# HGRN and gMLP mixing, top-two routed experts, gated convolution, dilated attention

A Trainium2 kernel in Tile, and a series of changes to it. Each change is traced through the code, then its result is given.

The residual stream `h` stays in SBUF for 512 tokens while three phases add to it: an HGRN and gMLP mixer, a routed expert layer, and a gated convolution followed by dilated attention. Large tiles share the 21 slots of tag `"w"`; `pump` loads weights ahead of use, gated by the counters `live` and `wlive`, and `get` or `moe_get` loads whatever is still missing. Dense products split each operand into a high and a low F32R part and run three TensorE passes into PSUM, and ScalarE and VectorE evacuate the banks. In the expert phase `gather` builds one-hot columns from slot codes, `pair` runs two experts of 64 slots each, and `combine` scatters the weighted outputs back into `h`; choices beyond 64 per expert go through `more(j)` inside runtime `tc.If` blocks. Tile inserts the semaphores between readers and writers, and a tile keeps its slot from its first write until its last access is done.

## The inputs

The reference program's inputs, by name, type and shape:

~~~text
x: float32 [1, 512, 1024]
norm1_gain: float32 [1, 1024]
w_in: float32 [1, 1024, 3072]
gmlp_v_gain: float32 [1, 512]
gmlp_w_s: float32 [1, 4, 128, 128]
gmlp_b_s: float32 [1, 4, 128]
hgrn_lower_bounds: float32 [2, 512]
hgrn_out_gain: float32 [1, 512]
w_out: float32 [1, 1024, 1024]
norm2_gain: float32 [1, 1024]
w_group_router: float32 [1, 1024, 4]
b_group_router: float32 [1, 4]
w_expert_router: float32 [1, 1024, 32]
b_expert_router: float32 [1, 32]
w_gate: float32 [1, 32, 1024, 512]
w_up: float32 [1, 32, 1024, 512]
w_down: float32 [1, 32, 512, 1024]
final_gain: float32 [1024]
c_2: float32 [1, 1024]
norm_g_2: float32 [2, 1024]
w_mod_2: float32 [2, 1024, 3072]
b_mod_2: float32 [2, 3072]
conv_w_in_2: float32 [1, 1024, 4096]
conv_k_2: float32 [1, 3, 1024]
conv_w_out_2: float32 [1, 1024, 1024]
dil_w_in_2: float32 [1, 1024, 8192]
dil_w_out_2: float32 [1, 1024, 1024]
swa_w_in_2: float32 [0, 1024, 2560]
swa_sink_2: float32 [0, 16]
swa_w_out_2: float32 [0, 1024, 1024]
diff_w_in_2: float32 [0, 1024, 4096]
diff_lambda_2: float32 [0, 4, 64]
diff_subln_g_2: float32 [0, 128]
diff_w_out_2: float32 [0, 1024, 1024]
final_g_2: float32 [1024]
~~~

## The kernel

This version passes the check below. Parts that the changes do not touch are left out, as marked.

~~~python
from collections import deque
from functools import partial
from contextlib import ExitStack
import concourse.bass as bass
import concourse.tile as tile
from concourse import mybir
from concourse._compat import with_exitstack
F32 = mybir.dt.float32
F32R = mybir.dt.float32r
BF = mybir.dt.bfloat16
I32 = mybir.dt.int32
AF = mybir.ActivationFunctionType
OP = mybir.AluOpType
AX = mybir.AxisListType
PSUM = bass.MemoryType.PSUM
S, D = 512, 1024
KT = D // 128
NT = S // 128
NE, NG, EPG = 32, 4, 8
CAP = 64
NEXTRA = 8
NPAIR = NE // 2
HEADS = 8
EPS = 1e-6
BIG = 1.0e6
NEG = -1.0e30
SLOTS = 21
# ... lines 28 to 36 left out
):
    nc = tc.nc
    V, A, P, T = nc.vector, nc.scalar, nc.gpsimd, nc.tensor
    dbg = dbg or {}
    cp = ctx.enter_context(tc.tile_pool(name="const", bufs=1))
    wp = ctx.enter_context(tc.tile_pool(name="big", bufs=SLOTS))
    sp = ctx.enter_context(tc.tile_pool(name="small", bufs=2))
    pp = ctx.enter_context(tc.tile_pool(name="psum", bufs=8, space=PSUM))
    ctx.enter_context(tc.manual_schedule())
    live = [0]
    def W(shape, dt=F32, name="w"):
        live[0] += 1
        return wp.tile(shape, dt, tag="w", name=name)
    def free(*ts):
        live[0] -= len(ts)
    def bank(shape=(128, 512), name="ps"):
        return pp.tile(list(shape), F32, tag="b", name=name)
    def mm(o, l, r, start, stop):
        T.matmul(o, l, r, start=start, stop=stop)
    specs = []
    loaded, parts, wlive = {}, {}, [0]
    at = {"load": 0, "split": 0, "taken": 0, "reserve": 2, "ahead": 2, "depth": 2, "most": SLOTS}
    def want(src, shape, cut=True):
        specs.append((src, shape, cut))
        return len(specs) - 1
    def emit_load():
        j = at["load"]
        src, shape, _ = specs[j]
        loaded[j] = W(shape, name="ld")
        wlive[0] += 0 if specs[j][2] else 1
        nc.sync.dma_start(loaded[j], src)
        at["load"] = j + 1
    def emit_split(cuts=1):
        j = at["split"]
        while at["load"] <= j:
            emit_load()
        _, shape, cut = specs[j]
        at["split"] = j + 1
        if cut:
            raw = loaded.pop(j)
            hi = W(shape, F32R, name="hi")
            lo = W(shape, F32R, name="lo")
            parts[j] = (hi, lo)
            n = shape[1] // cuts
            for a in range(cuts):
                r = slice(a * n, (a + 1) * n)
                A.activation(hi[:, r], raw[:, r], AF.Copy)
                V.tensor_tensor(lo[:, r], raw[:, r], hi[:, r].bitcast(F32), op=OP.subtract)
                if a == cuts - 1:
                    free(raw)
                yield
    def pump():
        while (at["load"] < len(specs) and at["load"] - at["split"] < at["depth"]
               and live[0] < SLOTS - at["reserve"] and wlive[0] < at["most"]):
            emit_load()
    def presplit():
        j = at["split"]
        if j < at["load"] and j < at["taken"] + at["ahead"] and live[0] < SLOTS - 1 and specs[j][2]:
            for _ in emit_split():
                pass
    def get(j):
        while at["split"] <= j:
            for _ in emit_split():
                pass
        at["taken"] = j + 1
        return parts.pop(j) if specs[j][2] else loaded.pop(j)
    side, back = deque(), deque()
    def step(queue):
        while queue:
            try:
                next(queue[0])
                return
            except StopIteration:
                queue.popleft()
    def drain(queue=side):
        while queue:
            step(queue)
    def feat_spec(src, c0):
        return want(src[:, c0:c0 + 256].rearrange("(k p) f -> p k f", p=128), [128, 8, 256])
    def tok_spec(src, c0, order=(0, 1)):
        return [want(src[a * 512:(a + 1) * 512, c0:c0 + 512].rearrange("(k p) f -> p k f", p=128),
                     [128, 4, 512]) for a in order]
    xr = x[0].rearrange("(t p) d -> p t d", p=128)
    h = cp.tile([128, NT, D], F32, name="h")
# ... lines 121 to 129 left out
    for t in range(NT):
        nc.sync.dma_start(h[:, t, :], xr[:, t, :])
        if t == 0:
            nc.sync.dma_start(g1[:, 0, :], norm1_gain[0:1, :].to_broadcast([128, D]))
            emit_load()
    ident = cp.tile([128, 128], F32, name="ident")
    ones = cp.tile([128, 128], F32, name="ones")
    jp = cp.tile([128, 128], F32, name="jp")
    P.iota(jp, pattern=[[1, 128]], base=0, channel_multiplier=-1, allow_small_or_imprecise_dtypes=True)
    V.tensor_scalar(ident, jp, 0.0, None, op0=OP.is_equal)
    mhalf = cp.tile([128, 8], F32, name="mhalf")
    V.memset(mhalf, -0.5)
    def rstd(out, ss, n, eps, w):
        P.tensor_scalar(out, ss, 1.0 / n, eps, op0=OP.mult, op1=OP.add)
        P.tensor_tensor(out, out, mhalf[:, :w], op=OP.pow)
    class Split:
        def __init__(self):
            self.t = {}
        def quad(self, a):
            if a not in self.t:
                self.t[a] = [W([128, 4, 512], F32R, name=n) for n in ("ah", "al")]
            return self.t[a]
        def __getitem__(self, k):
            hi, lo = self.quad(k // 4)
            return hi[:, k % 4, :], lo[:, k % 4, :]
        def free(self):
            for t in self.t.values():
                free(*t)
    def sumsq(t, src, out, junk):
        if t % 4 == 2:
            V.scalar_tensor_tensor(junk[:, 1, :], src, 1.0, src, op0=OP.mult, op1=OP.mult, accum_out=out)
        else:
            A.activation(junk[:, 0, :], src, AF.Square, accum_out=out)
    def turn_split(dst, half, t, src):
        pt = bank()
        c = slice(t * 128, (t + 1) * 128)
        for k in range(4):
            T.transpose(pt[:, k * 128:(k + 1) * 128], src[:, k * 128:(k + 1) * 128], ident)
        p3 = pt.rearrange("p (k s) -> p k s", k=4)
        hi, lo = dst.quad(half)
        A.activation(hi[:, :, c], p3, AF.Copy)
        V.tensor_tensor(lo[:, :, c], p3, hi[:, :, c].bitcast(F32), op=OP.subtract)
    LB, NB2, BS, NGC, BM, CK, CC = 0, 8, 16, 20, 36, 84, 108
    NROW = 116
    rows = cp.tile([NROW, 128], F32, name="rows")
    cols = cp.tile([128, NROW], F32, name="cols")
    ph = ExitStack()
    hp_ = ph.enter_context(tc.tile_pool(name="phase1", bufs=1))
    smask = hp_.tile([128, 512], F32, name="smask")
    cm_f = hp_.tile([128, 128], F32, name="cm_f")
    cmask = hp_.tile([128, 128], I32, name="cmask")
    sv = hp_.tile([128, 4, 2, 4], F32, name="sv")
    so = hp_.tile([128, 4, 4, 2], F32, name="so")
    dec = hp_.tile([128, 4, 8], F32, name="dec")
    lbt = hp_.tile([128, 6, 4], F32, name="lbt")
    lb, oml = lbt[:, 0, :], lbt[:, 1, :]
    RUN = 6
    def run_group(ps, terms, first=True, last=True):
        terms = list(terms)
        for n, (l, r) in enumerate(terms):
            mm(ps, l, r, first and n == 0, last and n == len(terms) - 1)
            if n % RUN == RUN - 1:
                yield
    def passes(pairs):
        for lh, ll, rh, rl in pairs:
            yield lh, rh
            yield lh, rl
            yield ll, rh
    def feat_job(j, act, evac, m0):
        hi, lo = get(j)
        for m in range(2):
            ps = bank()
            c = slice(m * 128, (m + 1) * 128)
            yield from run_group(ps, passes(
                (hi[:, k, c], lo[:, k, c], *act[k]) for k in range(KT)))
            evac(m0 + m, ps)
        free(hi, lo)
    def half_pass(ps, w, act, t, a, first, last):
        c = slice(t * 128, (t + 1) * 128)
        return run_group(ps, passes(
            (act[4 * a + k][0][:, c], act[4 * a + k][1][:, c], w[0][:, k, :], w[1][:, k, :])
            for k in range(4)), first, last)
    def tok_job(js, act, evac, order=(0, 1)):
        ps = {}
        for n, a in enumerate(order):
            w = get(js[n])
            for t in range(NT):
                if n == 0:
                    ps[t] = bank()
                yield from half_pass(ps[t], w, act, t, a, n == 0, n == 1)
                if n == 1:
                    evac(t, ps[t])
            free(*w)
    def tile_job(js, act, evac, order=(0, 1)):
        wts = [get(j) for j in js]
        for t in range(NT):
            ps = bank()
            for n, a in enumerate(order):
                yield from half_pass(ps, wts[n], act, t, a, n == 0, n == 1)
            evac(t, ps)
        free(*[b for w in wts for b in w])
    def drive(gen, every=2, back_every=2):
        n = 0
        for _ in gen:
            n += 1
            pump()
            presplit()
            if n % every == 0:
                step(side)
            if n % back_every == 0:
                step(back)
    mods = {}
    def mod_task(l, eng):
        acc = W([128, 2, D], name="acc")
        m = cp.tile([128, 24], F32, name=f"mod{l}")
        wms = deque()
        todo = [(part, n) for part in range(3) for n in range(4)]
        def load(part, n):
            wm = W([128, 2, D], name="wm")
            eng.dma_start(wm, w_mod_2[l, n * 256:(n + 1) * 256, part * D:(part + 1) * D]
                          .rearrange("(k p) f -> p k f", p=128))
            wms.append(wm)
        load(*todo[0])
        for i, (part, n) in enumerate(todo):
            if i + 1 < len(todo):
                load(*todo[i + 1])
            yield
# ... lines 257 to 280 left out
    def gate_rows(l, gb):
        for a in range(2):
            pt = bank()
            for k in range(4):
                T.transpose(pt[:, k * 128:(k + 1) * 128], mods[l][2][:, 4 * a + k:4 * a + k + 1].to_broadcast([128, 128]), ident)
            A.activation(gb[:, a * 512:(a + 1) * 512], pt, AF.Copy)
    cs = cp.tile([128, 8], F32, name="cs")
    xs = [W([128, 2, D], name="xs") for _ in range(2)]
    junk = W([128, 2, D], name="junk")
    ss1 = cp.tile([128, 8], F32, name="ss1")
    nT = Split()
    def norm1(t):
        x_t = xs[t // 2][:, t % 2, :]
        sumsq(t, h[:, t, :], ss1[:, t:t + 1], junk)
        rstd(ss1[:, 4 + t:5 + t], ss1[:, t:t + 1], D, EPS, 1)
        V.scalar_tensor_tensor(x_t, h[:, t, :], ss1[:, 4 + t:5 + t], g1[:, 0, :], op0=OP.mult, op1=OP.mult)
    def turn1(t):
        for half in range(2):
            turn_split(nT, half, t, xs[t // 2][:, t % 2, half * 512:(half + 1) * 512])
# ... lines 300 to 358 left out
    IV = W([128, 4, 512], name="iv")
    def ev_i(t, ps):
        A.activation(IV[:, t, :], ps, AF.Copy)
# ... lines 362 to 364 left out
    HA, HB = {}, {}
    HO = W([128, 4, 512], name="ho")
    def ev_f(m, ps):
        F, K = HA[m // 2][:, m % 2, :], HA[m // 2][:, 2 + m % 2, :]
        A.activation(F, ps, AF.Sigmoid)
        V.tensor_scalar(F, F, oml[:, m:m + 1], lb[:, m:m + 1], op0=OP.mult, op1=OP.add)
        V.tensor_scalar(K, F, -1.0, 1.0, op0=OP.mult, op1=OP.add)
    def ev_q(m, ps):
        Q = HB[m // 2][:, m % 2, :]
        A.activation(Q, ps, AF.Sigmoid)
        V.tensor_tensor(Q, ps, Q, op=OP.mult)
    def ch(ap):
        return ap.rearrange("p (c s) -> p c s", s=64)
    hgrn_done = []
    def hgrn(a):
# ... lines 380 to 405 left out
        SC, KDT = ([hd[:, i + l, :] for l in range(2)] for i in (0, 2))
        ST = W([128, 2, 8, 128], name="st")
# ... lines 408 to 439 left out
        for l in range(2):
# ... lines 441 to 455 left out
            sq = sp.tile([128, 512], F32, name="sq", tag="sq")
# ... lines 457 to 469 left out
    GV = W([128, 4, 512], name="gv")
    def ev_v(t, ps):
        gv = GV[:, t, :]
        A.activation(gv, ps, AF.Gelu)
        sq = sp.tile([128, 512], F32, name="sq", tag="sq")
        A.activation(sq, gv, AF.Square)
        V.tensor_reduce(sv[:, t, 0, :], sq.rearrange("p (g e) -> p g e", e=128), axis=AX.X, op=OP.add)
        rstd(sv[:, t, 1, :], sv[:, t, 0, :], 128, EPS, 4)
        g3 = gv.rearrange("p (g e) -> p g e", e=128)
        V.tensor_tensor(g3, g3, sv[:, t, 1, :, None].to_broadcast([128, 4, 128]), op=OP.mult)
        V.tensor_tensor(gv, gv, rowg[:, 0, :], op=OP.mult)
    drive(tok_job(j_v, nT, ev_v), every=1)
    MX = W([128, 4, 512], name="mx")
    def gmlp_mix():
        for n in range(4):
            pm = bank()
            for g in range(4):
                c = slice(g * 128, (g + 1) * 128)
                mm(pm[:, c], wsT[:, g, :], GV[:, n, c], True, True)
            V.tensor_tensor(MX[:, n, :].rearrange("p (g e) -> p g e", e=128),
                            pm.rearrange("p (g e) -> p g e", e=128),
                            cols[:, BS:BS + 4, None].to_broadcast([128, 4, 128]), op=OP.add)
            yield
        free(GV)
    side.append(gmlp_mix())
    cT = Split()
    def ev_g(t, ps):
        while len(hgrn_done) < 2:
            step(side)
        sg = sp.tile([128, 512], F32, name="sg", tag="sg")
        A.activation(sg, ps, AF.Sigmoid)
        V.tensor_tensor(sg, sg, ps, op=OP.mult)
        V.tensor_tensor(sg, sg, rowg[:, 1, :], op=OP.mult)
        V.tensor_tensor(HO[:, t, :], HO[:, t, :], sg, op=OP.mult)
    drive(tok_job(j_g, nT, ev_g))
    free(IV)
    def cat_b():
        yield
        yield
        for t in range(NT):
            turn_split(cT, 1, t, HO[:, t, :])
            yield
        free(HO)
    side.append(cat_b())
    def cat_a(t):
        yield
        turn_split(cT, 0, t, MX[:, t, :])
        yield
    def ev_u(t, ps):
        gu = sp.tile([128, 512], F32, name="gu", tag="sg")
        A.activation(gu, ps, AF.Gelu)
        V.tensor_tensor(MX[:, t, :], MX[:, t, :], gu, op=OP.mult)
        side.append(cat_a(t))
    drive(tok_job(j_u, nT, ev_u), every=1)
    nT.free()
    free(rowg)
    jg, ju, jd = {}, {}, {}
    for p in range(NPAIR):
        for d, w in ((jg, w_gate), (ju, w_up)):
            for a in range(2):
                for e in (2 * p, 2 * p + 1):
                    d[e, a] = want(w[0, e, a * 512:(a + 1) * 512, :].rearrange("(k q) f -> q k f", q=128),
                                   [128, 4, 512], False)
        for a in range(2):
            for e in (2 * p, 2 * p + 1):
                jd[e, a] = want(w_down[0, e, :, a * 512:(a + 1) * 512].rearrange("(k q) f -> q k f", q=128),
                                [128, 4, 512], False)
    def moe_get(j):
        at["split"] = at["taken"] = j + 1
        while at["load"] <= j:
            emit_load()
        return loaded.pop(j)
    ph.close()
    ph = ExitStack()
    rp = ph.enter_context(tc.tile_pool(name="phase2", bufs=1))
    def small(shape, name, dt=F32):
        return rp.tile(shape, dt, name=name)
    wr = small([128, KT, NG + NE], "wr", F32)
    rbias = small([128, NG + NE], "rbias", F32)
    io32 = small([128, NT, NE], "io32", F32)
    P.iota(io32, pattern=[[0, NT], [1, NE]], base=0, channel_multiplier=0, allow_small_or_imprecise_dtypes=True)
    io100 = small([128, NT, NE], "io100", F32)
    V.tensor_scalar(io100, io32, -100.0, None, op0=OP.add)
    io256 = small([128, 256], "io256", F32)
    P.iota(io256, pattern=[[1, 256]], base=0, channel_multiplier=0, allow_small_or_imprecise_dtypes=True)
    pcol = small([128, NPAIR + NEXTRA], "pcol", F32)
    P.iota(pcol, pattern=[[128, NPAIR + NEXTRA]], base=0, channel_multiplier=1, allow_small_or_imprecise_dtypes=True)
    ones_b = small([128, 128], "ones_b", BF)
    V.tensor_copy(ones_b, ones)
    tri_b = small([128, 128], "tri_b", BF)
    V.tensor_scalar(tri_b, jp, 0.0, None, op0=OP.is_gt)
    P.dma_start(wr[:, :, 0:NG], w_group_router[0].rearrange("(k p) g -> p k g", p=128))
    P.dma_start(wr[:, :, NG:], w_expert_router[0].rearrange("(k p) g -> p k g", p=128))
    P.dma_start(rbias[:, 0:NG], b_group_router[0:1, :].to_broadcast([128, NG]))
    P.dma_start(rbias[:, NG:], b_expert_router[0:1, :].to_broadcast([128, NE]))
    n2c = cols[:, NB2:NB2 + 8]
    V.tensor_tensor(wr, wr, n2c[:, :, None].to_broadcast([128, KT, NG + NE]), op=OP.mult)
    hH = [W([128, 2, D], F32R, name="hH") for _ in range(2)]
    hL = [W([128, 2, D], F32R, name="hL") for _ in range(2)]
    ss2 = small([128, 3, NT], "ss2")
    lg = small([128, NT, NG + NE], "lg")
    def route_half(t, a):
        c = slice(a * 512, (a + 1) * 512)
        sq = sp.tile([128, 512], F32, name="sq", tag="sq")
# ... lines 574 to 577 left out
        nr = sp.tile([128, 4, 128], F32, name="nr", tag="sg")
# ... lines 579 to 587 left out
        if a == 0:
            V.tensor_copy(lg[:, t, :], pl[:, :NG + NE])
        else:
            V.tensor_tensor(lg[:, t, :], lg[:, t, :], pl[:, :NG + NE], op=OP.add)
            V.scalar_tensor_tensor(lg[:, t, :], lg[:, t, :], r, rbias, op0=OP.mult, op1=OP.add)
            split_in(t)
        yield
    def split_in(t):
        r = ss2[:, 2, t:t + 1]
        H = hH[t // 2][:, t % 2, :]
        A.activation(H, h[:, t, :], AF.Copy, scale=r)
        V.scalar_tensor_tensor(hL[t // 2][:, t % 2, :], h[:, t, :], r, H.bitcast(F32), op0=OP.mult, op1=OP.subtract)
    def ev_o(a):
        def ev(t, ps):
            c = slice(a * 512, (a + 1) * 512)
            V.tensor_tensor(h[:, t, c], h[:, t, c], ps, op=OP.add)
            side.append(route_half(t, a))
        return ev
    at["depth"], at["reserve"], at["most"] = 30, 4, 8
    drive(tok_job(j_o[0], cT, ev_o(0), (1, 0)), every=1)
    drain(back)
    free(MX)
    at["reserve"] = 2
    drive(tile_job(j_o[1], cT, ev_o(1), (1, 0)), every=1)
    cT.free()
    if "h1" in dbg:
        nc.sync.dma_start(dbg["h1"].rearrange("(t p) d -> p t d", p=128), h)
    at["reserve"], at["most"] = 0, 14
    pump()
    drain()
    def bc(ap, shape):
        return ap.to_broadcast(shape)
    gl = lg[:, :, 0:NG]
    el = lg[:, :, NG:]
# ... lines 622 to 627 left out
    mb = small([128, NT, NE], "mb", BF)
    def first_max(src, n, io, m, idx, oh, tmp):
        V.tensor_reduce(m, src, axis=AX.X, op=OP.max)
        V.tensor_tensor(tmp, src, bc(m[:, :, None], [128, NT, n]), op=OP.is_equal)
        V.scalar_tensor_tensor(tmp, tmp, -100.0, io, op0=OP.mult, op1=OP.add)
        V.tensor_reduce(idx, tmp, axis=AX.X, op=OP.min)
        V.tensor_tensor(oh, io100, bc(idx[:, :, None], [128, NT, n]), op=OP.is_equal) if n == NE else \
            V.tensor_tensor(oh, io100[:, :, :NG], bc(idx[:, :, None], [128, NT, n]), op=OP.is_equal)
    first_max(gl, NG, io32[:, :, :NG], gm, gi, ga, gb)
    V.tensor_tensor(gb, gl, bc(gm[:, :, None], [128, NT, NG]), op=OP.subtract)
    A.activation(gb, gb, AF.Exp)
    V.tensor_scalar(ga, ga, -NEG, NEG, op0=OP.mult, op1=OP.add)
# ... lines 640 to 648 left out
    for t in range(NT):
        c = slice(t * NE, (t + 1) * NE)
        for u in range(t + 1):
            mm(pr[:, c], ones_b if u < t else tri_b, mb[:, u, :], u == 0, u == t)
    c = slice(NT * NE, (NT + 1) * NE)
    for u in range(NT):
        mm(pr[:, c], ones_b, mb[:, u, :], u == 0, u == NT - 1)
    rk = small([128, 2, NT], "rk")
    cnt = small([128, NE], "cnt")
    for c in range(2):
        V.tensor_tensor(eb, pr[:, :NT * NE].rearrange("p (t e) -> p t e", e=NE), on1[c], op=OP.mult)
        V.tensor_reduce(rk[:, c, :], eb, axis=AX.X, op=OP.add)
    V.tensor_copy(cnt, pr[:, NT * NE:(NT + 1) * NE])
    sl, ov = small([128, 2, NT], "sl"), small([128, 2, NT], "ov")
    V.tensor_scalar(sl, ii, float(CAP), 100.0 * CAP, op0=OP.mult, op1=OP.add)
    V.tensor_tensor(sl, sl, rk, op=OP.add)
    V.tensor_scalar(ov, rk, float(CAP), BIG, op0=OP.is_ge, op1=OP.mult)
    V.tensor_tensor(sl, sl, ov, op=OP.add)
    V.tensor_reduce(gs, gb, axis=AX.X, op=OP.add)
    V.tensor_tensor(tq, mx[:, 1, :], mx[:, 0, :], op=OP.subtract)
    A.activation(w2, tq, AF.Exp)
    V.tensor_scalar(w1, w2, 1.0, None, op0=OP.add)
    V.tensor_tensor(w1, w1, gs, op=OP.mult)
    V.reciprocal(w1, w1)
    V.tensor_tensor(w2, w2, w1, op=OP.mult)
    RW = W([128, 4, 512], name="RW")
    def rows_of(n, src):
        pt = bank()
        for t in range(NT):
            T.transpose(pt[:, t * 128:(t + 1) * 128], bc(src[:, t:t + 1], [128, 128]), ident)
        if n % 2:
            A.activation(RW[:, n, :], pt, AF.Copy)
        else:
            V.tensor_copy(RW[:, n, :], pt)
    for n, src in enumerate((sl[:, 0, :], sl[:, 1, :], w1, w2)):
        rows_of(n, src)
    at["reserve"], at["most"] = 0, 12
    pump()
    XT, OT, OHT = {}, {}, {}
    wsl = small([128, 2, NPAIR + NEXTRA], "wsl")
    s256 = small([128, 2, NT], "s256")
    def gather(q, codes=None):
        V.tensor_scalar(s256, sl if codes is None else codes, -256.0 * q, None, op0=OP.add)
        og = W([128, 2, NT, 256], F32R, name="og")
        ohr = og[:, 0]
        for t in range(NT):
            V.tensor_scalar(og[:, 1, t, :], io256, s256[:, 0, t:t + 1], None, op0=OP.is_equal)
            V.scalar_tensor_tensor(ohr[:, t, :], io256, s256[:, 1, t:t + 1], og[:, 1, t, :].bitcast(F32),
                                   op0=OP.is_equal, op1=OP.add)
        XT[q] = W([128, KT, 256], name="XT")
        for k in range(KT):
            px = bank()
            n = 0
            for t in range(NT):
                for src in (hH, hL):
                    mm(px[:, :256], src[t // 2][:, t % 2, k * 128:(k + 1) * 128], ohr[:, t, :], n == 0, n == 7)
                    n += 1
            A.activation(XT[q][:, k, :], px[:, :256], AF.Copy, scale=n2c[:, k:k + 1])
        free(og)
    def two_half(ps, lhs, ws, n):
        for k in range(n):
            for e in range(2):
                mm(ps[64 * e:64 * e + 64], lhs(e, k), ws[e, k // 4][:, k % 4, :], k == 0, k == n - 1)
    def pair(p, fetch, between, last=False, drop=False):
        X = XT[p // 2]
        off = (p % 2) * 128
        ms = W([128, 4, 512], name="ms")
        sil, ht = ms[:, 0, :], ms[:, 1, :]
        tmp = sp.tile([128, 512], F32, name="tmp", tag="sq")
        oht = sp.tile([128, 512], F32R, name="oht", tag="sg")
        pc = pcol[:, p:p + 1]
        V.tensor_scalar(tmp, RW[:, 0, :], pc, None, op0=OP.is_equal)
        V.scalar_tensor_tensor(oht, RW[:, 1, :], pc, tmp, op0=OP.is_equal, op1=OP.add)
        for c in range(2):
            V.scalar_tensor_tensor(tmp, RW[:, c, :], pc, RW[:, 2 + c, :], op0=OP.is_equal, op1=OP.mult,
                                   accum_out=wsl[:, c, p:p + 1])
        V.tensor_tensor(wsl[:, 0, p:p + 1], wsl[:, 0, p:p + 1], wsl[:, 1, p:p + 1], op=OP.add)
        def wfree(ws):
            wlive[0] -= len(ws)
            free(*ws.values())
            ws.clear()
            pump()
        pg, pu = bank(), bank()
        for n, ps in enumerate((pg, pu)):
            for a in range(2):
                ws = {(e, 0): fetch(n, e, a) for e in range(2)}
                for k in range(4):
                    for e in range(2):
                        mm(ps[64 * e:64 * e + 64], X[:, 4 * a + k, off + 64 * e:off + 64 * e + 64],
                           ws[e, 0][:, k, :], a + k == 0, 4 * a + k == 7)
                wfree(ws)
        if drop:
            free(X)
        A.activation(sil, pg, AF.Silu)
        V.tensor_tensor(sil, sil, pu, op=OP.mult)
        between()
        pt = bank()
        for k in range(4):
            T.transpose(pt[:, k * 128:(k + 1) * 128], sil[:, k * 128:(k + 1) * 128], ident)
        A.activation(ht, pt, AF.Copy)
        free(ms)
        O = W([128, 2, D], F32R, name="O")
        OT[p] = (O[:, 0, :], O[:, 1, :], O)
        OHT[p] = oht
        for a in range(2):
            po = bank()
            c = slice(a * 512, (a + 1) * 512)
            ws = {(e, 0): fetch(2, e, a) for e in range(2)}
            two_half(po, lambda e, k: ht[:, k * 128 + 64 * e:k * 128 + 64 * e + 64], ws, 4)
            wfree(ws)
            A.activation(OT[p][0][:, c], po, AF.Copy, scale=wsl[:, 0, p:p + 1])
            V.scalar_tensor_tensor(OT[p][1][:, c], po, wsl[:, 0, p:p + 1], O[:, 0, c].bitcast(F32),
                                   op0=OP.mult, op1=OP.subtract)
            if last:
                combine(p, (a,))
    def combine(p, halves=(0, 1)):
        for t in range(NT):
            for a in halves:
                c = slice(a * 512, (a + 1) * 512)
                pb = bank()
                for n in range(2):
                    mm(pb, OHT[p][:, t * 128:(t + 1) * 128], OT[p][n][:, c], n == 0, n == 1)
                V.tensor_tensor(h[:, t, c], h[:, t, c], pb, op=OP.add)
        if halves[-1] == 1:
            free(OT[p][2])
    def static(p):
        return lambda n, e, a: moe_get(jd[2 * p + e, a] if n == 2 else (jg, ju)[n][2 * p + e, a])
    xb, xe = small([128, 4, NE], "xb"), small([1, 16, NE], "xe")
    xi, xj = small([1, 17], "xi", I32), small([1, 16], "xj")
    xbas = small([128, 2, NT], "xbas")
    def count_more():
        V.tensor_scalar(xb[:, 0, :], cnt, float(CAP), None, op0=OP.is_gt)
        for n in range(2, S // CAP):
            V.scalar_tensor_tensor(xb[:, 0, :], cnt, float(CAP * n), xb[:, 0, :], op0=OP.is_gt, op1=OP.add)
        V.tensor_tensor_scan(xb[:, 1, :], ones[:, :NE], xb[:, 0, :], 0.0, op0=OP.mult, op1=OP.add)
        V.tensor_tensor(xb[:, 2, :], xb[:, 1, :], xb[:, 0, :], op=OP.subtract)
        V.tensor_tensor(xe, xb[0:1, 1:2, :].to_broadcast([1, 16, NE]), io256[0:1, 0:16, None].to_broadcast([1, 16, NE]),
                        op=OP.is_le)
        V.tensor_reduce(xj, xe, axis=AX.X, op=OP.add)
        V.tensor_scalar(xi[:, 0:16], xj, float(NE - 1), None, op0=OP.min)
        V.tensor_copy(xi[:, 16:17], xb[0:1, 1, NE - 1:NE])
        return nc.values_load(xi[0:1, 16:17], min_val=0, max_val=16)
    def dynamic(j):
        ex = [nc.sync.value_load(xi[0:1, 2 * j + e:2 * j + e + 1], min_val=0, max_val=NE - 1) for e in range(2)]
        def fetch(n, e, a):
            t = W([128, 4, 512], name="wx")
            wlive[0] += 1
            src = (w_gate, w_up, w_down)[n][0, bass.ds(ex[e], 1)]
            src = src[:, :, a * 512:(a + 1) * 512] if n == 2 else src[:, a * 512:(a + 1) * 512, :]
            nc.sync.dma_start(t, src.rearrange("o (k q) f -> q (o k) f", q=128))
            return t
        return fetch
    def more_codes():
        for c in range(2):
            V.tensor_tensor(eb, on1[c], xb[:, 2:3, :].to_broadcast([128, NT, NE]), op=OP.mult)
            V.tensor_reduce(xbas[:, c, :], eb, axis=AX.X, op=OP.add)
        V.tensor_scalar(xbas, xbas, float(CAP), CAP * (NE - 1.0), op0=OP.mult, op1=OP.add)
        V.tensor_tensor(xbas, xbas, rk, op=OP.add)
        V.tensor_scalar(ov, rk, float(CAP), -BIG, op0=OP.is_lt, op1=OP.mult)
        V.tensor_tensor(xbas, xbas, ov, op=OP.add)
        for c in range(2):
            rows_of(c, xbas[:, c, :])
    def more(j):
        gather(NPAIR // 2 + j // 2, xbas)
        pair(NPAIR + j, dynamic(j), lambda: None, True, True)
    gather(0)
    n_more = None
    for p in range(NPAIR):
        def between():
            if p:
                combine(p - 1)
            if p % 2 and p < NPAIR - 1:
                gather(p // 2 + 1)
        pair(p, static(p), between, p == NPAIR - 1, p % 2)
        at["most"] = 10
        if p == 0:
            n_more = count_more()
    at["most"] = 0
    with tc.If(n_more > 0):
        more_codes()
        more(0)
    with tc.If(n_more > 2):
        for j in range(1, NEXTRA):
            with tc.If(n_more > 2 * j):
                more(j)
    at["most"] = 10
    free(*hL, *hH, RW)
    ph.close()
    ph = ctx.enter_context(ExitStack())
    rp = ph.enter_context(tc.tile_pool(name="phase3", bufs=1))
    if "h2" in dbg:
        nc.sync.dma_start(dbg["h2"].rearrange("(t p) d -> p t d", p=128), h)
    def load_row(src):
        t = W([128, 2, D], name="row")
        nc.scalar.dma_start(t[:, 0, :], src.to_broadcast([128, D]))
        return t
    ci = conv_w_in_2[0]
    j_c = [[feat_spec(ci, g * D + 256 * j) for g in (1, 2, 0, 3)] for j in range(4)]
    j_co = [tok_spec(conv_w_out_2[0], 512 * a) for a in range(2)]
    di = dil_w_in_2[0]
    j_d = [[feat_spec(di, g * D + 256 * hp) for g in (3, 4, 5, 0, 1, 2, 6, 7)] for hp in range(4)]
    j_do = [tok_spec(dil_w_out_2[0], 512 * a) for a in range(2)]
    def norm_part(t, xs2, junk, ss, fg=None):
        c = h[:, t, :]
        if fg is not None:
            sumsq(t, c, ss[:, 0, t:t + 1], junk)
            rstd(ss[:, 1, t:t + 1], ss[:, 0, t:t + 1], D, EPS, 1)
            V.scalar_tensor_tensor(c, c, ss[:, 1, t:t + 1], fg[:, 0, :], op0=OP.mult, op1=OP.mult)
        sumsq(t + 1, c, ss[:, 2, t:t + 1], junk)
        rstd(ss[:, 3, t:t + 1], ss[:, 2, t:t + 1], D, EPS, 1)
        V.tensor_scalar(xs2[t // 2][:, t % 2, :], c, ss[:, 3, t:t + 1], None, op0=OP.mult)
    def norm_evac(l, banks, dst, order=False):
        sh, sc, _ = mods[l]
        for k in range(KT):
            val = sp.tile([128, 512], F32, name="sq", tag="sq")
            src, out_ = banks[k], val
            if order:
                src = src.rearrange("p (i c) -> p c i", c=4)
                out_ = val.rearrange("p (c i) -> p c i", c=4)
            hi, lo = dst[k]
            A.activation(out_, src, AF.Identity, bias=sh[:, k:k + 1], scale=sc[:, k:k + 1])
            if k % 2:
                A.activation(hi, val, AF.Copy)
            else:
                V.tensor_copy(hi, val)
            V.tensor_tensor(lo, val, hi.bitcast(F32), op=OP.subtract)
    def transposes(t, xs2, banks, ks):
        for k in ks:
            T.transpose(banks[k][:, t * 128:(t + 1) * 128], xs2[t // 2][:, t % 2, k * 128:(k + 1) * 128], ident)
    at.update(ahead=2, depth=2, reserve=2, most=SLOTS)
    pump()
    fg = load_row(final_gain[None, :])
    xs = [W([128, 2, D], name="xs") for _ in range(2)]
    junk = W([128, 2, D], name="junk")
    ssx = rp.tile([128, 4, NT], F32, name="ssx")
    banks = [bank(name="tb") for _ in range(KT)]
    for t in range(NT):
        norm_part(t, xs, junk, ssx, fg)
        transposes(t, xs, banks, range(KT))
    if "x2" in dbg:
        nc.sync.dma_start(dbg["x2"].rearrange("(t p) d -> p t d", p=128), h)
    free(*xs, junk, fg)
    hT = Split()
    norm_evac(0, banks, hT)
    yT = Split()
    back.append(mod_task(1, P))
    consts2 = {}
    def mask_task():
        rope = rp.tile([128, 4, 512], F32, name="rope")
# ... lines 898 to 900 left out
        for c in range(4):
            md = sp.tile([128, 512], F32, name="md", tag="sg")
            P.iota(md.rearrange("p (c j) -> p c j", c=4), pattern=[[-1, 4], [-4, 128]], base=c,
                   channel_multiplier=4, allow_small_or_imprecise_dtypes=True)
            V.tensor_tensor(md, md, md, op=OP.mult)
            V.tensor_scalar(msk[:, c, :], md, 4096.0, NEG, op0=OP.is_gt, op1=OP.mult)
            yield
        m2k = rp.tile([128, 256], F32, name="m2k")
        V.tensor_tensor(m2k[:, 0:128], jp, jp, op=OP.mult)
        V.tensor_scalar(m2k[:, 0:128], m2k[:, 0:128], 4096.0, NEG, op0=OP.is_gt, op1=OP.mult)
        md = sp.tile([128, 512], F32, name="md", tag="sg")
        mi = md[:, 0:128].bitcast(I32)
        V.tensor_scalar(mi, jp, 0.25, None, op0=OP.mult)
        V.tensor_scalar(md[:, 128:256], mi, 4.0, None, op0=OP.mult)
        V.tensor_tensor(md[:, 128:256], md[:, 128:256], jp, op=OP.is_equal)
        V.tensor_scalar(m2k[:, 128:256], md[:, 128:256], -NEG, NEG, op0=OP.mult, op1=OP.add)
        consts2["m"] = (rope, msk, m2k)
        yield
    back.append(mask_task())
    CV = {}
    def ev_conv(j, g):
        def ev(m, ps):
            if g == 0 and m == 0:
                CV[j] = W([128, 2, 2, 512], name="cv")
            k = 2 * j + m
# ... lines 926 to 934 left out
            elif g == 2:
                V.tensor_tensor(cv, ps, cv, op=OP.mult)
            else:
                A.activation(t, ps, AF.Silu)
                V.tensor_tensor(cv, cv, t, op=OP.mult)
                hi, lo = yT[k]
                A.activation(hi, cv, AF.Copy)
                V.tensor_tensor(lo, cv, hi.bitcast(F32), op=OP.subtract)
                if m == 1:
                    free(CV[j])
        return ev
    for j in range(4):
        for g in range(4):
# ... lines 948 to 950 left out
    def gated(l, gb):
        gate_rows(l, gb)
        def add(t, a, ps):
            c = slice(a * 512, (a + 1) * 512)
            tm = sp.tile([128, 512], F32, name="sg", tag="sg")
            V.tensor_tensor(tm, ps, gb[:, c], op=OP.mult)
            V.tensor_tensor(h[:, t, c], h[:, t, c], tm, op=OP.add)
        return add
    xs = [W([128, 2, D], name="xs") for _ in range(2)]
    junk = W([128, 2, D], name="junk")
    gb0 = W([128, 2, D], name="gb")
    add0 = gated(0, gb0[:, 0, :])
    def ev_co(a, t, ps):
        add0(t, a, ps)
        if a == 1:
            norm_part(t, xs, junk, ssx)
# ... lines 967 to 976 left out
    hT = Split()
    norm_evac(1, banks, hT, True)
    rope, msk, m2k = consts2["m"]
    yT = Split()
    QK, ZV = {}, {}
    SCALE = 128.0 ** -0.5
    def ev_rope(hp, g, kq):
        def ev(m, ps):
            dst = QK[hp, g][:, 2 * kq + m, :]
            sw = sp.tile([128, 512], F32, name="sq", tag="sq")
            A.activation(sw[0:64], ps[64:128], AF.Copy)
            A.activation(sw[64:128], ps[0:64], AF.Copy)
            V.tensor_tensor(dst, ps, rope[:, 0, :], op=OP.mult)
            P.tensor_tensor(sw, sw, rope[:, 1, :], op=OP.mult)
            V.tensor_tensor(dst, dst, sw, op=OP.add)
        return ev
    def v_job(hp):
        hi, lo = get(j_d[hp][6])
        v = ZV[hp][:, 2:4, :].rearrange("p a (b f) -> p (a b) f", b=2)
        for t in range(NT):
            ps = bank()
            c = slice(t * 128, (t + 1) * 128)
            yield from run_group(ps[:, :256], passes(
                (hT[k][0][:, c], hT[k][1][:, c], hi[:, k, :], lo[:, k, :])
                for k in range(KT)))
            A.activation(v[:, t, :], ps[:, :256], AF.Copy)
        free(hi, lo)
    def ev_z(hp):
        def ev(m, ps):
            A.activation(ZV[hp][:, m, :], ps, AF.Silu)
        return ev
    st8 = rp.tile([128, 2, 8], F32, name="st8")
    def attend(hp, m):
# ... lines 1010 to 1012 left out
        v = ZV[hp][:, 2:4, :].rearrange("p a (b f) -> p (a b) f", b=2)[:, :, m * 128:(m + 1) * 128]
        at_ = W([128, 2, 1024], name="at")
        pT = W([128, 4, 512], name="pT")
        def score(c):
            cs_ = slice(c * 128, (c + 1) * 128)
            s1, s2 = bank(), bank()
            mm(s1, q[0][:, cs_], k_[0], True, True)
            for g in (1, 2):
                mm(s2[:, (g - 1) * 128:g * 128], q[g][:, cs_], k_[g][:, cs_], True, True)
            p = at_[:, c % 2, :]
            st = st8[:, c % 2, :]
# ... lines 1024 to 1031 left out
        def turn(c):
            pt = bank()
            for j in range(4):
                T.transpose(pt[:, j * 128:(j + 1) * 128], at_[:, c % 2, j * 128:(j + 1) * 128], ident)
            A.activation(pT[:, :, c * 128:(c + 1) * 128], pt.rearrange("p (j s) -> p j s", j=4), AF.Copy)
# ... lines 1037 to 1049 left out
        y = sp.tile([128, 512], F32, name="sq", tag="sq")
# ... lines 1051 to 1076 left out
    ssf = rp.tile([128, 2, NT], F32, name="ssf")
    outr = out[0].rearrange("(t p) d -> p t d", p=128)
    def ev_do(a, t, ps):
        add1(t, a, ps)
        if a == 1:
            c = h[:, t, :]
            sumsq(t, c, ssf[:, 0, t:t + 1], junk)
            rstd(ssf[:, 1, t:t + 1], ssf[:, 0, t:t + 1], D, EPS, 1)
            V.scalar_tensor_tensor(ot[t // 2][:, t % 2, :], c, ssf[:, 1, t:t + 1], fg2[:, 0, :],
                                   op0=OP.mult, op1=OP.mult)
            nc.sync.dma_start(outr[:, t, :], ot[t // 2][:, t % 2, :])
# ... lines 1088 to 1091 left out
_INS = ['x', 'norm1_gain', 'w_in', 'gmlp_v_gain', 'gmlp_w_s', 'gmlp_b_s', 'hgrn_lower_bounds',
# ... lines 1093 to 1096 left out
def _rope_tables():
    import numpy as np
    inv = np.float32(10000.0) ** (-np.arange(0, 128, 2, dtype=np.float32) / np.float32(128))
    ang = np.arange(S, dtype=np.float32)[:, None] * inv[None, :].astype(np.float32)
    order = np.arange(S).reshape(128, 4).T.reshape(-1)
    c, s = np.cos(ang)[order].T, np.sin(ang)[order].T
    return (np.ascontiguousarray(np.concatenate([c, c], 0), np.float32),
            np.ascontiguousarray(np.concatenate([-s, s], 0), np.float32))
def kernel(**inputs):
# ... lines 1106 to 1113 left out
    for name, a in given.items():
        arrays[f"in_{name}_dram"] = a
        args.append(nc.dram_tensor(f"in_{name}_dram", a.shape, mybir.dt.from_np(a.dtype),
                                   kind="ExternalInput").ap())
    args.append(nc.dram_tensor("out_0_dram", (1, S, D), F32, kind="ExternalOutput").ap())
# ... lines 1119 to 1123 left out
~~~

## The check

Each version is built for the chip and then run in the instruction-level simulator with its race detector on. The run must end, and the outputs must be finite and agree with the reference within bounds. A version can fail by a data race (a PSUM bank conflict among them), a semaphore race, a deadlock, NaN or inf, wrong values, a read of memory that it has not written, or a refusal by the build. The simulator fills memory that was never written with NaN and refuses most reads of bytes that still belong to an earlier tile. Tile gives a tile its slot at its first write; tiles of one tag take their slots in the order in which the code first writes them, while other ready work may be reordered; a deadlock over slots is found when the kernel is built.

## Change 1, to the kernel above

This one passes the check and is taken as given; a later change starts from it.

~~~diff
--- before.py
+++ after.py
@@ -55,7 +55,7 @@
         T.matmul(o, l, r, start=start, stop=stop)
     specs = []
     loaded, parts, wlive = {}, {}, [0]
-    at = {"load": 0, "split": 0, "taken": 0, "reserve": 2, "ahead": 2, "depth": 2, "most": SLOTS}
+    at = {"load": 0, "split": 0, "taken": 0, "reserve": 2, "ahead": 2, "depth": 2, "most": SLOTS, "last": 10000}
     def want(src, shape, cut=True):
         specs.append((src, shape, cut))
         return len(specs) - 1
~~~

## Change 2, on top of change 1

~~~diff
--- before.py
+++ after.py
@@ -86,7 +86,7 @@
                     free(raw)
                 yield
     def pump():
-        while (at["load"] < len(specs) and at["load"] - at["split"] < at["depth"]
+        while (at["load"] < min(at["last"], len(specs)) and at["load"] - at["split"] < at["depth"]
                and live[0] < SLOTS - at["reserve"] and wlive[0] < at["most"]):
             emit_load()
     def presplit():
@@ -672,7 +672,7 @@
     V.reciprocal(w1, w1)
     V.tensor_tensor(w2, w2, w1, op=OP.mult)
     RW = W([128, 4, 512], name="RW")
-    def rows_of(n, src):
+    def rows_of(RW, n, src):
         pt = bank()
         for t in range(NT):
             T.transpose(pt[:, t * 128:(t + 1) * 128], bc(src[:, t:t + 1], [128, 128]), ident)
@@ -680,8 +680,9 @@
             A.activation(RW[:, n, :], pt, AF.Copy)
         else:
             V.tensor_copy(RW[:, n, :], pt)
+    WT = RW
     for n, src in enumerate((sl[:, 0, :], sl[:, 1, :], w1, w2)):
-        rows_of(n, src)
+        rows_of(RW, n, src)
     at["reserve"], at["most"] = 0, 12
     pump()
     XT, OT, OHT = {}, {}, {}
@@ -709,7 +710,7 @@
         for k in range(n):
             for e in range(2):
                 mm(ps[64 * e:64 * e + 64], lhs(e, k), ws[e, k // 4][:, k % 4, :], k == 0, k == n - 1)
-    def pair(p, fetch, between, last=False, drop=False):
+    def pair(p, fetch, RW, between, last=False, drop=False):
         X = XT[p // 2]
         off = (p % 2) * 128
         ms = W([128, 4, 512], name="ms")
@@ -720,7 +721,7 @@
         V.tensor_scalar(tmp, RW[:, 0, :], pc, None, op0=OP.is_equal)
         V.scalar_tensor_tensor(oht, RW[:, 1, :], pc, tmp, op0=OP.is_equal, op1=OP.add)
         for c in range(2):
-            V.scalar_tensor_tensor(tmp, RW[:, c, :], pc, RW[:, 2 + c, :], op0=OP.is_equal, op1=OP.mult,
+            V.scalar_tensor_tensor(tmp, RW[:, c, :], pc, WT[:, 2 + c, :], op0=OP.is_equal, op1=OP.mult,
                                    accum_out=wsl[:, c, p:p + 1])
         V.tensor_tensor(wsl[:, 0, p:p + 1], wsl[:, 0, p:p + 1], wsl[:, 1, p:p + 1], op=OP.add)
         def wfree(ws):
@@ -807,31 +808,38 @@
         V.tensor_scalar(ov, rk, float(CAP), -BIG, op0=OP.is_lt, op1=OP.mult)
         V.tensor_tensor(xbas, xbas, ov, op=OP.add)
         for c in range(2):
-            rows_of(c, xbas[:, c, :])
+            rows_of(RX, c, xbas[:, c, :])
     def more(j):
         gather(NPAIR // 2 + j // 2, xbas)
-        pair(NPAIR + j, dynamic(j), lambda: None, True, True)
+        pair(NPAIR + j, dynamic(j), RX, lambda: None, True, True)
+    RX = W([128, 2, 512], name="RX")
+    P.memset(RX, 0.0)
     gather(0)
+    LATE = NPAIR - 2
     n_more = None
     for p in range(NPAIR):
+        if p == LATE:
+            combine(p - 1)
+            at["most"] = 0
+            with tc.If(n_more > 0):
+                more_codes()
+                more(0)
+            with tc.If(n_more > 2):
+                for j in range(1, NEXTRA):
+                    with tc.If(n_more > 2 * j):
+                        more(j)
+            at["most"] = 0
         def between():
-            if p:
+            if p and p != LATE:
                 combine(p - 1)
             if p % 2 and p < NPAIR - 1:
                 gather(p // 2 + 1)
-        pair(p, static(p), between, p == NPAIR - 1, p % 2)
-        at["most"] = 10
+        at["last"] = jg[2 * LATE, 0] if p < LATE else len(specs)
+        pair(p, static(p), RW, between, p == NPAIR - 1, p % 2)
+        at["most"] = 10 if p < LATE else 0
         if p == 0:
             n_more = count_more()
-    at["most"] = 0
-    with tc.If(n_more > 0):
-        more_codes()
-        more(0)
-    with tc.If(n_more > 2):
-        for j in range(1, NEXTRA):
-            with tc.If(n_more > 2 * j):
-                more(j)
-    at["most"] = 10
+    free(RX)
     free(*hL, *hH, RW)
     ph.close()
     ph = ctx.enter_context(ExitStack())
@@ -876,7 +884,6 @@
         for k in ks:
             T.transpose(banks[k][:, t * 128:(t + 1) * 128], xs2[t // 2][:, t % 2, k * 128:(k + 1) * 128], ident)
     at.update(ahead=2, depth=2, reserve=2, most=SLOTS)
-    pump()
     fg = load_row(final_gain[None, :])
     xs = [W([128, 2, D], name="xs") for _ in range(2)]
     junk = W([128, 2, D], name="junk")
~~~

The change moves the overflow `tc.If` blocks ahead of pair `LATE`, gives them their own row buffer `RX`, caps `pump` by `at["last"]`, and drops a later `pump()`. Two things are to be checked: whether the tag `"w"` tiles held around the moved blocks leave `more` the slots it needs, and whether phase-three loads reach every `get` with `at["last"]` left at its loop value.

When `p == LATE`, that is 14, `combine(p - 1)` has consumed pair 13's `O`, pair 13 has dropped `XT[6]`, and `at["last"]` has stopped `pump` at pair 14's first weight. Tag `"w"` still holds `RW`, `RX`, `XT[7]` (gathered in pair 13's `between`), two `hH` and two `hL`. That is 7 of 21, so 14 are free. A `tc.If` block is scheduled as one unit, so it starts only when enough slots for its body are free. `more(0)` fills `og`, `XT[8]`, `ms`, `O` and twelve `wx` (three matrices, two halves, two experts): 16.

None of the seven can go back earlier. Pairs 14 and 15, behind the block, read `XT[7]` and `RW`; the blocks themselves read `RX`, `hH` and `hL`. The block waits for more than the 14 free slots, and the holders of the rest wait for the block.

The second place holds. `at["last"]` keeps the spec count from before phase three, so `pump` loads no `j_c` spec, but `get` runs `emit_split`, whose `while at["load"] <= j:` loads it.

Verdict: it deadlocks.

Result: the version deadlocked.

~~~text
DeadlockException: Deadlock detected!
Tile og_4482 (needed by I-4460, BassTileConditionalBlock from kernel.py::824) is waiting for a slot of tag 'w' of pool 'big' (bufs=21); only 7 of that tag's slots are held (by RW_1893, RX_1925, XT_4318, hH_1412, hH_1413, hL_1414, hL_1415), but this control-flow block can't start until as many are free as its body uses.
If the tiles on a line above must be live at the same time, raise bufs= for their tag or give some of them another tag.
  line 1126, in kernel: with _tile.TileContext(nc) as tc:
~~~

## Change 3, to the kernel above

~~~diff
--- before.py
+++ after.py
@@ -876,7 +876,6 @@
         for k in ks:
             T.transpose(banks[k][:, t * 128:(t + 1) * 128], xs2[t // 2][:, t % 2, k * 128:(k + 1) * 128], ident)
     at.update(ahead=2, depth=2, reserve=2, most=SLOTS)
-    pump()
     fg = load_row(final_gain[None, :])
     xs = [W([128, 2, D], name="xs") for _ in range(2)]
     junk = W([128, 2, D], name="junk")
~~~

The change removes the `pump()` call between `at.update` and `load_row(final_gain[None, :])` at the start of the third phase. Two things are to be checked: whether the new order of first writes to tag `"w"` among `fg`, `xs`, `junk`, `hT` and the weight loads always finds a free slot, and whether every `j_c` spec is still loaded before its `get` returns.

With `depth` 2, the removed call could only write up to two raw weight tiles early. Now `fg`, two `xs` and `junk` are written first, 4 slots, then the four tiles of `hT`, then `raw`, `hi` and `lo` of the first `get`. Even with `RW`, `hH` and `hL` counted as still held, that is 5 + 4 + 4 + 3 = 16 of 21. The last accesses of those five stand earlier in the code, so their release waits for nothing here. At the first `pump()` in `drive`, one spec has been split; the old code had two loaded and the new has one, and both now load up to the third, behind the same `live[0] < SLOTS - at["reserve"]` test.

The last `moe_get` leaves `at["load"]` and `at["split"]` equal, at the first `j_c` index. `feat_job` opens with `hi, lo = get(j)`. `get` loops while `at["split"] <= j`, and `emit_split` runs `emit_load()` until `at["load"]` passes the spec. Tile orders the `A.activation` that fills `hi` after that DMA, so each weight has arrived before it is used.

Verdict: it passes the check.

Result: the version passed the check.

## Change 4, to the kernel above

~~~diff
--- before.py
+++ after.py
@@ -687,8 +687,8 @@
     XT, OT, OHT = {}, {}, {}
     wsl = small([128, 2, NPAIR + NEXTRA], "wsl")
     s256 = small([128, 2, NT], "s256")
-    def gather(q, codes=None):
-        V.tensor_scalar(s256, sl if codes is None else codes, -256.0 * q, None, op0=OP.add)
+    def gather(q):
+        V.tensor_scalar(s256, sl, -256.0 * q, None, op0=OP.add)
         og = W([128, 2, NT, 256], F32R, name="og")
         ohr = og[:, 0]
         for t in range(NT):
@@ -773,21 +773,29 @@
             free(OT[p][2])
     def static(p):
         return lambda n, e, a: moe_get(jd[2 * p + e, a] if n == 2 else (jg, ju)[n][2 * p + e, a])
+    gather(0)
+    for p in range(NPAIR):
+        def between():
+            if p:
+                combine(p - 1)
+            if p % 2 and p < NPAIR - 1:
+                gather(p // 2 + 1)
+        pair(p, static(p), between, p == NPAIR - 1, p % 2)
+        at["most"] = 10
     xb, xe = small([128, 4, NE], "xb"), small([1, 16, NE], "xe")
     xi, xj = small([1, 17], "xi", I32), small([1, 16], "xj")
     xbas = small([128, 2, NT], "xbas")
-    def count_more():
-        V.tensor_scalar(xb[:, 0, :], cnt, float(CAP), None, op0=OP.is_gt)
-        for n in range(2, S // CAP):
-            V.scalar_tensor_tensor(xb[:, 0, :], cnt, float(CAP * n), xb[:, 0, :], op0=OP.is_gt, op1=OP.add)
-        V.tensor_tensor_scan(xb[:, 1, :], ones[:, :NE], xb[:, 0, :], 0.0, op0=OP.mult, op1=OP.add)
-        V.tensor_tensor(xb[:, 2, :], xb[:, 1, :], xb[:, 0, :], op=OP.subtract)
-        V.tensor_tensor(xe, xb[0:1, 1:2, :].to_broadcast([1, 16, NE]), io256[0:1, 0:16, None].to_broadcast([1, 16, NE]),
-                        op=OP.is_le)
-        V.tensor_reduce(xj, xe, axis=AX.X, op=OP.add)
-        V.tensor_scalar(xi[:, 0:16], xj, float(NE - 1), None, op0=OP.min)
-        V.tensor_copy(xi[:, 16:17], xb[0:1, 1, NE - 1:NE])
-        return nc.values_load(xi[0:1, 16:17], min_val=0, max_val=16)
+    V.tensor_scalar(xb[:, 0, :], cnt, float(CAP), None, op0=OP.is_gt)
+    for n in range(2, S // CAP):
+        V.scalar_tensor_tensor(xb[:, 0, :], cnt, float(CAP * n), xb[:, 0, :], op0=OP.is_gt, op1=OP.add)
+    V.tensor_tensor_scan(xb[:, 1, :], ones[:, :NE], xb[:, 0, :], 0.0, op0=OP.mult, op1=OP.add)
+    V.tensor_tensor(xb[:, 2, :], xb[:, 1, :], xb[:, 0, :], op=OP.subtract)
+    V.tensor_tensor(xe, xb[0:1, 1:2, :].to_broadcast([1, 16, NE]), io256[0:1, 0:16, None].to_broadcast([1, 16, NE]),
+                    op=OP.is_le)
+    V.tensor_reduce(xj, xe, axis=AX.X, op=OP.add)
+    V.tensor_scalar(xi[:, 0:16], xj, float(NE - 1), None, op0=OP.min)
+    V.tensor_copy(xi[:, 16:17], xb[0:1, 1, NE - 1:NE])
+    n_more = nc.values_load(xi[0:1, 16:17], min_val=0, max_val=16)
     def dynamic(j):
         ex = [nc.sync.value_load(xi[0:1, 2 * j + e:2 * j + e + 1], min_val=0, max_val=NE - 1) for e in range(2)]
         def fetch(n, e, a):
@@ -805,24 +813,12 @@
         V.tensor_scalar(xbas, xbas, float(CAP), CAP * (NE - 1.0), op0=OP.mult, op1=OP.add)
         V.tensor_tensor(xbas, xbas, rk, op=OP.add)
         V.tensor_scalar(ov, rk, float(CAP), -BIG, op0=OP.is_lt, op1=OP.mult)
-        V.tensor_tensor(xbas, xbas, ov, op=OP.add)
-        for c in range(2):
-            rows_of(c, xbas[:, c, :])
+        V.tensor_tensor(sl, xbas, ov, op=OP.add)
+        rows_of(0, sl[:, 0, :])
+        rows_of(1, sl[:, 1, :])
     def more(j):
-        gather(NPAIR // 2 + j // 2, xbas)
+        gather(NPAIR // 2 + j // 2)
         pair(NPAIR + j, dynamic(j), lambda: None, True, True)
-    gather(0)
-    n_more = None
-    for p in range(NPAIR):
-        def between():
-            if p:
-                combine(p - 1)
-            if p % 2 and p < NPAIR - 1:
-                gather(p // 2 + 1)
-        pair(p, static(p), between, p == NPAIR - 1, p % 2)
-        at["most"] = 10
-        if p == 0:
-            n_more = count_more()
     at["most"] = 0
     with tc.If(n_more > 0):
         more_codes()
~~~

The change runs the overflow count after the static pair loop instead of inside it, and has `more_codes` write its codes into `sl`, which `gather` then always reads. Two things are to be checked: whether every use of the static codes in `sl` comes before `more_codes` overwrites them, and whether `cnt` still holds the expert counts when `xb`, `xi` and `n_more` are computed.

The static codes in `sl` have two kinds of reader: the `rows_of` transposes that fill `RW`, and the `V.tensor_scalar` at the head of `gather`. `gather(0)` precedes the loop, and the last static call is `gather(7)`, in `between` at `p` = 13. `V.tensor_tensor(sl, xbas, ov, op=OP.add)` stands after the whole loop, inside the first `tc.If`, and Tile makes it wait for those reads. Rows 0 and 1 of `RW` are rewritten there too, behind pair 15's comparisons; rows 2 and 3 keep `w1` and `w2`. The second block needs `n_more > 2`, which implies the first ran, so every `more(j)` reads the overflow codes that `xbas` used to carry.

`cnt` is a tile of its own in the `phase2` pool, filled from `pr` by `V.tensor_copy` before the experts start. `gather`, `pair` and `combine` write PSUM banks, loaded weight tiles, `s256`, `og`, `XT`, `ms`, `tmp`, `oht`, `wsl`, `O` and `h`, so the counts survive the loop. `xb`, `xi` and `values_load` then follow in the same sequence, ahead of the first `tc.If`.

Verdict: it passes the check.

Result: the version passed the check.
